# A change to a kernel

A Trainium2 kernel in Tile for eight cores. Each change is traced through the code before it is run; then its result is given, and at the end why.

## The inputs

From the reference program:

~~~python
D_MODEL = 1024
BATCH = 1
SEQ = 512
DEPTH = 1
CONV_DIM = 1024
CONV_WIDTH = 3
DIFF_HEADS = 8
DIFF_HEAD_DIM = 64
DIFF_V_DIM = 2 * DIFF_HEAD_DIM
Q_BLOCK = 128
N_BUCKETS = 32
MAX_DISTANCE = 128
MEM_LEN = 256
CROSS_HEADS = 4
CROSS_HEAD_DIM = D_MODEL // CROSS_HEADS
PEER_HEADS = 8
N_KEYS = 128
N_EXPERTS = N_KEYS * N_KEYS
PEER_TOPK = 16
PEER_DK = 256
PEER_DK_HALF = PEER_DK // 2
PEER_CHUNK = 128
IN_SPLITS = [CONV_DIM, CONV_DIM, CONV_DIM,
             DIFF_HEADS * 2 * DIFF_HEAD_DIM,
             DIFF_HEADS * 2 * DIFF_HEAD_DIM,
             DIFF_HEADS * DIFF_V_DIM,
             D_MODEL, D_MODEL]
IN_COLS = sum(IN_SPLITS)
kernel_name = "hybrid_conv_diffattn_peer_block"
~~~

The reference program's inputs, by name, type and shape, before any split over the cores:

~~~text
x: bfloat16 [1, 512, 1024]
mem: bfloat16 [1, 256, 1024]
norm_mix_g: bfloat16 [1, 1024]
w_in: bfloat16 [1, 1024, 8192]
conv_w: bfloat16 [1, 3, 1024]
w_conv_out: bfloat16 [1, 1024, 1024]
lambda_q1: bfloat16 [1, 64]
lambda_k1: bfloat16 [1, 64]
lambda_q2: bfloat16 [1, 64]
lambda_k2: bfloat16 [1, 64]
subln_g: bfloat16 [1, 128]
w_attn_out: bfloat16 [1, 1024, 1024]
w_mix_out: bfloat16 [1, 1024, 1024]
rel_bias: bfloat16 [32, 8]
norm_cross_g: bfloat16 [1, 1024]
norm_mem_g: bfloat16 [1, 1024]
w_cq: bfloat16 [1, 1024, 1024]
w_ckv: bfloat16 [1, 1024, 2048]
w_co: bfloat16 [1, 1024, 1024]
norm_ffn_g: bfloat16 [1, 1024]
w_pq: bfloat16 [1, 1024, 2048]
sub_keys: bfloat16 [1, 2, 8, 128, 128]
peer_u: bfloat16 [1, 16384, 1024]
peer_v: bfloat16 [1, 16384, 1024]
final_g: bfloat16 [1024]
~~~

## The kernel

This version passes the check below.

~~~python
import math
import numpy as np
import concourse.bass as bass
from concourse import mybir
BF = mybir.dt.bfloat16
F16 = mybir.dt.float16
F32 = mybir.dt.float32
U16 = mybir.dt.uint16
I32 = mybir.dt.int32
AF = mybir.ActivationFunctionType
ALU = mybir.AluOpType
AX = mybir.AxisListType
ALL = ("core_a", "core_b", "hbm")
GROUPS = [list(range(8))]
def input_shard_spec():
    return {
        "peer_u": (None, ALL, None),
        "peer_v": (None, ALL, None),
        "rel_bias": (None, ALL),
    }
def _bucket_table():
    d = np.arange(-127, 256)
    n = np.maximum(d, 0)
    nf = np.maximum(n, 1).astype(np.float32)
    large = 16 + (np.log(nf / np.float32(16)) / np.float32(math.log(8.0)) * np.float32(16)).astype(np.int32)
    large = np.minimum(large, 31)
    b = np.where(n < 16, n, large)
    oh = np.zeros((33, 383), np.float32)
    for m in range(383):
        if d[m] >= 0:
            oh[b[m], m] += 1.0
            oh[31, m] -= 1.0
        else:
            oh[32, m] = -1e30
    return oh
def kernel(tc, ins, outs):
    nc = tc.nc
    pid = nc.sync.partition_id()
    tok0 = pid * 64
    col0 = pid * 128
    out = outs[0][0]
    def act(o, i, f, **k):
        return nc.scalar.activation(o, i, f, **k)
    def tt(o, a, b, op, e=None):
        return (e or nc.vector).tensor_tensor(o, a, b, op)
    def stt(o, a, s, b, op0, op1, **k):
        return nc.vector.scalar_tensor_tensor(o, a, s, b, op0, op1, **k)
    def ts(o, a, s1, s2, op0, op1=None, e=None, **k):
        if op1 is None:
            return (e or nc.vector).tensor_scalar(o, a, s1, None, op0, **k)
        return (e or nc.vector).tensor_scalar(o, a, s1, s2, op0, op1, **k)
    mm = nc.tensor.matmul
    ident_np = nc.inline_tensor(np.eye(128, dtype=np.float32), name="c_ident")
    oh_np = nc.inline_tensor(_bucket_table(), name="c_oh")
    iota_np = nc.inline_tensor(np.tile(np.repeat(np.arange(128, dtype=np.float16), 16), (128, 1)), name="c_iota")
    slots = []
    for a in range(16):
        nb = 16 if a == 0 else 8 if a == 1 else 5 if a < 4 else 3 if a < 8 else 1
        slots += [(a, b) for b in range(nb)]
    NS = len(slots)
    slotid_np = nc.inline_tensor(np.tile(np.arange(NS, dtype=np.float32), (128, 1)), name="c_slot")
    fscr = nc.dram_tensor("fscr", [1, 384], F32)
    with tc.sbuf_pool(name="P", bufs=1) as P, tc.sbuf_pool(name="W", bufs=8) as W, tc.psum_pool(
        name="ps", bufs=1
    ) as PS:
        def pmm(shape=(128, 512), dt=F32, n="mm"):
            return PS.tile(list(shape), dt, name="mm", tag="mm", bufs=3)
        def ptp(shape, dt):
            return PS.tile(list(shape), dt, name="tp", tag="tp", bufs=2)
        def psm(shape, dt=F32):
            return PS.tile(list(shape), dt, name="sm", tag="sm", bufs=1)
        def pbig(shape, dt=F32):
            return PS.tile(list(shape), dt, name="bg", tag="bg", bufs=1)
        def w16(shape, dt=BF, n="w16"):
            return W.tile(list(shape), dt, name=n, tag="w16")
        pa_cm = tc.sbuf_pool(name="A", bufs=1)
        A = pa_cm.__enter__()
        def t2(shape, dt, n):
            return A.tile(list(shape), dt, name=n, tag="t2", bufs=6)
        ms_cm = tc.manual_schedule()
        ms_cm.__enter__()
        def gated(ins, dep):
            if dep is not None:
                tc.add_manual_dep(
                    ins.ins,
                    dep.ins.name,
                    mybir.DependencyInfo(mybir.DependencyClass.Sync, mybir.DependencyReason.DATA),
                    reason="load order",
                )
        warm = A.tile([128, 256], BF, name="warm")
        nc.vector.memset(warm[:], 0.0)
        wps = pbig((128, 256))
        for _ in range(18):
            mm(wps[:], warm[:, 0:128], warm[:], start=True, stop=True)
        identf = P.tile([128, 128], F32, name="identf")
        nc.gpsimd.dma_start(out=identf[:], in_=ident_np[:, :])
        gv0 = A.tile([8, 128], BF, name="gv0")
        nc.gpsimd.dma_start(out=gv0[:], in_=ins["norm_mix_g"][0].rearrange("(k p) -> k p", p=128))
        rb = A.tile([33, 1], BF, name="rb")
        nc.vector.memset(rb[:], 1.0)
        nc.gpsimd.dma_start(out=rb[0:32, :], in_=ins["rel_bias"][:, :])
        ohm = A.tile([33, 383], F32, name="ohm")
        nc.gpsimd.dma_start(out=ohm[:], in_=oh_np[:, :])
        xn = [t2([128, 1024], BF, "xn") for _ in range(4)]
        for h in (slice(0, 512), slice(512, 1024)):
            for tb in range(4):
                e = nc.sync if tb < 2 else nc.scalar
                e.dma_start(out=xn[tb][:, h], in_=ins["x"][0, tb * 128 : tb * 128 + 128, h])
        nc.scalar.preload_act_table_set("natural_log_exp_and_others")
        vecs = A.tile([48, 128], BF, name="vecs")
        nc.vector.memset(vecs[:], 0.0)
        for r, n in ((1, "norm_cross_g"), (2, "norm_mem_g"), (3, "norm_ffn_g")):
            nc.gpsimd.dma_start(out=vecs[r * 8 : r * 8 + 8, :], in_=ins[n][0].rearrange("(k p) -> k p", p=128))
        nc.gpsimd.dma_start(out=vecs[32:40, :], in_=ins["final_g"].rearrange("(k p) -> k p", p=128))
        nc.gpsimd.dma_start(out=vecs[40:41, :], in_=ins["subln_g"][:, :])
        for r, n in enumerate(["lambda_q1", "lambda_k1", "lambda_q2", "lambda_k2"]):
            nc.gpsimd.dma_start(out=vecs[44 + r : 45 + r, 0:64], in_=ins[n][:, :])
        onesf = P.tile([128, 128], F32, name="onesf")
        nc.vector.memset(onesf[:], 1.0)
        onesb = P.tile([128, 128], BF, name="onesb")
        nc.vector.memset(onesb[:], 1.0)
        epst = P.tile([128, 3], F32, name="epst")
        nc.vector.memset(epst[:, 0:1], 1e-6)
        nc.vector.memset(epst[:, 1:2], 1e-5)
        nc.vector.memset(epst[:, 2:3], -math.log(16.0))
        identb = P.tile([128, 128], BF, name="identb")
        identh = P.tile([128, 128], F16, name="identh")
        nc.vector.tensor_copy(identb[:], identf[:])
        nc.vector.tensor_copy(identh[:], identf[:])
        rbf = A.tile([33, 1], F32, name="rbf")
        nc.vector.tensor_copy(rbf[:], rb[:])
        w_in = w16([128, 8, 8, 128], n="w_in")
        wiv = ins["w_in"][0].rearrange("(k p) (s c) -> p s k c", p=128, s=8)
        def load_in(*ss):
            for s in ss:
                nc.sync.dma_start(out=w_in[:, s], in_=wiv[:, s, :, bass.ds(col0, 128)])
        load_in(3, 4, 5)
        frow = A.tile([1, 383], F32, name="frow")
        hank = A.tile([128, 256], F32, name="hank")
        memw = w16([128, 8192], n="memw")
        xhl = w16([128, 2, 8, 512], F16, n="xhl")
        xhi, xlo = xhl[:, 0], xhl[:, 1]
        def bias_row():
            fps = psm([1, 383])
            mm(fps[:], rbf[:], ohm[:], start=True, stop=True)
            nc.vector.tensor_copy(frow[:], fps[:])
            nc.sync.dma_start(out=fscr[:, 0:383], in_=frow[:])
            nc.sync.dma_start(out=hank[:], in_=bass.AP(fscr[:, :].tensor, 0, [[1, 128], [1, 256]]))
        def rstd_of(o, ss, n, eps):
            act(o, ss, AF.Ln, scale=1.0 / n, bias=epst[:, eps : eps + 1])
            act(o, o, AF.Exp, scale=-0.5)
        vt = P.tile([128, 48], F32, name="vt")
        gm1 = P.tile([128, 8], F32, name="gm1")
        tpv = ptp([128, 8], BF)
        nc.tensor.transpose(tpv[:], gv0[:], identb[0:8, 0:8])
        nc.vector.tensor_copy(gm1[:], tpv[:])
        def proj(s, p=None, lo=True, hi=True):
            p = p or pmm()
            for part, on in ((xhi, hi), (xlo, lo)):
                if on:
                    for k in range(8):
                        mm(
                            p[:],
                            w_in[:, s, k],
                            part[:, k],
                            start=(part is xhi and k == 0),
                            stop=(k == 7 and (part is xlo or not lo)),
                        )
            return p
        ssx = A.tile([128, 4], F32, name="ssx")
        rx = A.tile([128, 4], F32, name="rx")
        R = A.tile([128, 512], F32, name="R")
        R8 = A.tile([128, 512], F32, name="R8")
        R2 = A.tile([128, 512], F32, name="R2")
        def xsq(tb):
            jq = t2([128, 1024], BF, "jq")
            act(jq[:], xn[tb][:], AF.Square, accum_out=ssx[:, tb : tb + 1])
        pq_, pk_ = pmm(), pmm()
        tps_ = {}
        def x_t(k):
            tps_[k] = tp = ptp([128, 512], BF)
            for tb in range(4):
                nc.tensor.transpose(tp[:, tb * 128 : tb * 128 + 128], xn[tb][:, k * 128 : k * 128 + 128], identb[:])
            if k:
                for _ in range(2):
                    mm(wps[:], warm[:, 0:128], warm[:], start=True, stop=True)
        def x_hl(k):
            tp = tps_[k]
            act(xhi[:, k], tp[:], AF.Copy, scale=gm1[:, k : k + 1])
            stt(xlo[:, k], tp[:], gm1[:, k : k + 1], xhi[:, k], ALU.mult, ALU.subtract)
        def qk_hi(p, s_, k):
            mm(p[:], w_in[:, s_, k], xhi[:, k], start=(k == 0), stop=False)
        x_t(0)
        x_t(1)
        bias_row()
        for k in range(8):
            x_hl(k)
            if k < 6:
                x_t(k + 2)
            if k == 3:
                for kk in range(4):
                    qk_hi(pq_, 3, kk)
            if k > 3:
                qk_hi(pq_, 3, k)
        for k in range(8):
            qk_hi(pk_, 4, k)
        load_in(1, 2, 0, 6, 7)
        nc.sync.dma_start(out=vecs[41:44, :], in_=ins["conv_w"][0, :, bass.ds(col0, 128)])
        memh = memw[:].bitcast(F16)
        mn = memw[:, 0:2048].rearrange("p (k c) -> p k c", k=2)
        wkv = memw[:, 2048:4096].rearrange("p (s k c) -> p s k c", s=2, k=8)
        mhi = memh[:, 4096:6144].rearrange("p (k m) -> p k m", k=8)
        mlo = memh[:, 6144:8192].rearrange("p (k m) -> p k m", k=8)
        nc.sync.dma_start(out=mn, in_=ins["mem"][0].rearrange("(k p) c -> p k c", p=128))
        wkvv = ins["w_ckv"][0].rearrange("(k p) (s c) -> p s k c", p=128, s=2)
        for s in range(2):
            nc.sync.dma_start(out=wkv[:, s], in_=wkvv[:, s, :, bass.ds(col0, 128)])
        xo = A.tile([64, 1024], BF, name="xo")
        nc.sync.dma_start(out=xo[:], in_=ins["x"][0, bass.ds(tok0, 64), :])
        keysn = P.tile([128, 2, 128], BF, name="keysn")
        def neww():
            return w16([128, 8, 1024])
        def loadw(t, name, ks=range(0, 8, 2), dep=None, c0=0):
            v = ins[name][0].rearrange("(k p) c -> p k c", p=128)
            for k in ks:
                gated(nc.sync.dma_start(out=t[:, k : k + 2], in_=v[:, k : k + 2, c0 : c0 + 1024]), dep)
        wconv, wattn, wmix, wcq = (neww() for _ in range(4))
        loadw(wconv, "w_conv_out")
        loadw(wattn, "w_attn_out")
        loadw(wmix, "w_mix_out")
        kr = w16([128, 8192], F16)
        kva = kr[:, 0:6144].rearrange("p (r f) -> p r f", r=8)
        uview = ins["peer_u"][0].rearrange("(i p) d -> p i d", p=128)
        uns = []
        def uload(n, dep=None):
            for _ in range(n):
                un = P.tile([128, 1024], BF, name="un", bufs=4)
                gated(nc.sync.dma_start(out=un[:], in_=uview[:, len(uns), :]), dep)
                uns.append(un[:])
        for tb in range(4):
            xsq(tb)
        rstd_of(rx[:], ssx[:], 1024, 0)
        proj(3, pq_, hi=False)
        proj(4, pk_, hi=False)
        rps = psm([128, 512])
        for tb in range(4):
            dg = A.tile([128, 128], F32, name="dg", bufs=4)
            ts(dg[:], identf[:], rx[:, tb : tb + 1], None, ALU.mult)
            mm(rps[:, tb * 128 : tb * 128 + 128], onesf[:], dg[:], start=True, stop=True)
        vv = A.tile([128, 4, 128], F16, name="vv")
        pv_ = pmm((128, 4, 128))
        for tb in range(4):
            for k in range(8):
                mm(pv_[:, tb], xhi[:, k, tb * 128 : tb * 128 + 128], w_in[:, 5, k], start=(k == 0), stop=(k == 7))
        act(R8[:], rps[:], AF.Copy, scale=0.125)
        act(R[:], rps[:], AF.Copy)
        act(R2[:], R[:], AF.Square)
        def hilo(p, r, n):
            f = t2([128, 512], F32, n)
            hi = A.tile([128, 512], F16, name=n + "h")
            lo = A.tile([128, 512], F16, name=n + "l")
            tt(f[:], p[:], r[:], ALU.mult)
            act(hi[:], f[:], AF.Copy)
            tt(lo[:], f[:], hi[:], ALU.subtract)
            return hi, lo
        qh, ql = hilo(pq_, R8, "q")
        kh, kl = hilo(pk_, R, "k")
        for tb in range(4):
            act(vv[:, tb], pv_[:, tb], AF.Copy, scale=rx[:, tb : tb + 1])
        tpv = ptp([128, 48], BF)
        nc.tensor.transpose(tpv[:], vecs[:], identb[0:48, 0:48])
        nc.vector.tensor_copy(vt[:], tpv[:])
        gmix, gcr, gmem, gffn, gfin = (vt[:, 8 * i : 8 * i + 8] for i in range(5))
        subg = P.tile([128, 1], F32, name="subg")
        ts(subg[:], vt[:, 40:41], 0.8, None, ALU.mult)
        lp = P.tile([128, 2], F32, name="lp")
        tt(lp[:, 0:1], vt[:, 44:45], vt[:, 45:46], ALU.mult)
        tt(lp[:, 1:2], vt[:, 46:47], vt[:, 47:48], ALU.mult)
        lps = psm([128, 2])
        mm(lps[:], onesf[:], lp[:], start=True, stop=True)
        le = P.tile([128, 2], F32, name="le")
        act(le[:], lps[:], AF.Exp)
        nlam = P.tile([128, 1], F32, name="nlam")
        tt(nlam[:], le[:, 1:2], le[:, 0:1], ALU.subtract)
        ts(nlam[:], nlam[:], -0.2, None, ALU.add)
        DD = A.tile([128, 256], F32, name="DD")
        nc.vector.tensor_copy(DD[:], hank[:, ::-1])
        snz = P.tile([128, 8, 2, 64], F16, name="snz")
        sng = P.tile([128, 8, 2, 64], F32, name="sng")
        oT = P.tile([128, 512], F16, name="oT")
        rz_ = P.tile([128, 8, 2, 64], F16, name="rz_")
        ro = P.tile([128, 8, 64], F16, name="ro")
        rg = P.tile([128, 8, 2, 64], F32, name="rg")
        def send(cc_, sem, dst, src, pat, kind="rearrange"):
            inc = cc_.remote_dma_broadcast_einops(dst, src, remote_sem=sem, **{kind: pat})
            cc_.wait_inc(sem, inc, acquire=[dst])
        ab = {}
        def att_s(i):
            w = (i + 1) * 128
            S = pbig((128, 2, 512))
            qs = slice(i * 128, i * 128 + 128)
            for c in range(2):
                cs = slice(c * 64, c * 64 + 64)
                mm(S[:, c, 0:w], qh[cs, qs], kh[cs, 0:w], start=True, stop=False)
                mm(S[:, c, 0:w], qh[cs, qs], kl[cs, 0:w], start=False, stop=False)
                mm(S[:, c, 0:w], ql[cs, qs], kh[cs, 0:w], start=False, stop=True)
            if i == 0:
                tt(S[:, :, 0:128], S[:, :, 0:128], DD[:, 128:256].unsqueeze(1).to_broadcast([128, 2, 128]), ALU.add)
            else:
                tt(S[:, :, w - 256 : w], S[:, :, w - 256 : w], DD[:].unsqueeze(1).to_broadcast([128, 2, 256]), ALU.add)
            nm = A.tile([128, 2], F32, name="nm", bufs=2)
            nc.vector.tensor_reduce(nm[:], S[:, :, 0:w], AX.X, ALU.max, negate=True)
            pe = A.tile([128, 2, 512], F16, name="pe", bufs=2)
            z = A.tile([128, 2], F32, name="z", bufs=2)
            for c in range(2):
                act(pe[:, c, 0:w], S[:, c, 0:w], AF.Exp, bias=nm[:, c : c + 1], accum_out=z[:, c : c + 1])
            rz = A.tile([128, 3], F32, name="rz", bufs=2)
            nc.vector.reciprocal(rz[:, 0:2], z[:])
            tt(rz[:, 2:3], rz[:, 1:2], z[:, 0:1], ALU.mult)
            tt(rz[:, 2:3], rz[:, 2:3], nlam[:], ALU.mult)
            at = A.tile([128, 512], F16, name="at", bufs=2)
            stt(at[:, 0:w], pe[:, 1, 0:w], rz[:, 2:3], pe[:, 0, 0:w], ALU.mult, ALU.add)
            ab[i] = (at, rz)
        def att_p(i):
            at, rz = ab[i]
            tp = ptp([128, 4, 128], F16)
            for j in range(i + 1):
                nc.tensor.transpose(tp[:, j], at[:, j * 128 : j * 128 + 128], identh[:])
            aT = A.tile([128, 4, 128], F16, name="aT", bufs=2)
            act(aT[:, 0 : i + 1], tp[:, 0 : i + 1], AF.Copy)
            ab[i] = (aT, rz)
        def att_v(i):
            aT, rz = ab[i]
            po = psm([128, 128])
            for j in range(i + 1):
                mm(po[:], aT[:, j], vv[:, j], start=(j == 0), stop=(j == i))
            sso = A.tile([128, 1], F32, name="sso", bufs=2)
            jk = A.tile([128, 128], F32, name="jk", bufs=2)
            act(jk[:], po[:], AF.Square, scale=rz[:, 0:1], accum_out=sso[:])
            rstd_of(sso[:], sso[:], 128, 1)
            tt(sso[:], sso[:], rz[:, 0:1], ALU.mult)
            on = A.tile([128, 128], F16, name="on", bufs=2)
            ts(on[:], po[:], sso[:], None, ALU.mult)
            ab[i] = on
        def att_t(i):
            tp = ptp([128, 128], F16)
            nc.tensor.transpose(tp[:], ab[i][:], identh[:])
            return act(oT[:, i * 128 : i * 128 + 128], tp[:], AF.Copy, scale=subg[:])
        def bl(t):
            return t[:, 0:512].rearrange("p (s t) -> p s t", s=8)
        ssm = A.tile([128, 2], F32, name="ssm")
        rm = A.tile([128, 2], F32, name="rm")
        kvs = P.tile([128, 3, 256], F16, name="kvs")
        Rm = A.tile([128, 256], F32, name="Rm")
        def mem_stats():
            for tb in range(2):
                act(t2([128, 1024], BF, "jq")[:], mn[:, tb], AF.Square, accum_out=ssm[:, tb : tb + 1])
            rstd_of(rm[:], ssm[:], 1024, 0)
            rps = psm([128, 256])
            for tb in range(2):
                dg = A.tile([128, 128], F32, name="dg", bufs=4)
                ts(dg[:], identf[:], rm[:, tb : tb + 1], None, ALU.mult)
                mm(rps[:, tb * 128 : tb * 128 + 128], onesf[:], dg[:], start=True, stop=True)
            act(Rm[:], rps[:], AF.Copy)
        def mem_t(ks):
            for k in ks:
                tp = ptp([128, 256], BF)
                for tb in range(2):
                    nc.tensor.transpose(tp[:, tb * 128 : tb * 128 + 128], mn[:, tb, k * 128 : k * 128 + 128], identb[:])
                act(mhi[:, k], tp[:], AF.Copy, scale=gmem[:, k : k + 1])
                stt(mlo[:, k], tp[:], gmem[:, k : k + 1], mhi[:, k], ALU.mult, ALU.subtract)
        def mem_k():
            p = pmm((128, 256))
            for k in range(8):
                mm(p[:], wkv[:, 0, k], mhi[:, k], start=(k == 0), stop=False)
                mm(p[:], wkv[:, 0, k], mlo[:, k], start=False, stop=(k == 7))
            kf = A.tile([128, 256], F32, name="kf")
            tt(kf[:], p[:], Rm[:], ALU.mult)
            act(kvs[:, 0], kf[:], AF.Copy)
            tt(kvs[:, 1], kf[:], kvs[:, 0], ALU.subtract)
        def mem_v():
            p = pmm((128, 2, 128))
            for mt in range(2):
                ms = slice(mt * 128, mt * 128 + 128)
                for k in range(8):
                    mm(p[:, mt], mhi[:, k, ms], wkv[:, 1, k], start=(k == 0), stop=(k == 7))
            for mt in range(2):
                act(kvs[:, 2, mt * 128 : mt * 128 + 128], p[:, mt], AF.Copy, scale=rm[:, mt : mt + 1])
        mem_stats()
        ms_cm.__exit__(None, None, None)
        ET = mybir.EngineType
        ms_cm = tc.manual_schedule(engines={ET.PE, ET.SP, ET.Pool})
        ms_cm.__enter__()
        p = proj(1)
        with tc.high_priority():
            att_s(0)
        cc = t2([128, 512], F32, "cc")
        tt(cc[:], p[:], R2[:], ALU.mult)
        mem_t((0, 1))
        p = proj(2)
        att_p(0)
        with tc.high_priority():
            att_s(1)
        u = A.tile([128, 514], F32, name="u")
        nc.vector.memset(u[:, 0:2], 0.0)
        tt(u[:, 2:514], p[:], cc[:], ALU.mult)
        mem_t((2, 3))
        cv = t2([128, 512], F32, "cv")
        act(cv[:], u[:, 2:514], AF.Copy, scale=vt[:, 43:44])
        p = proj(0)
        att_v(0)
        with tc.high_priority():
            att_s(2)
        mem_t((4, 5))
        stt(cv[:], u[:, 1:513], vt[:, 42:43], cv[:], ALU.mult, ALU.add)
        stt(cv[:], u[:, 0:512], vt[:, 41:42], cv[:], ALU.mult, ALU.add)
        tt(cv[:], cv[:], R[:], ALU.mult)
        zz = t2([128, 512], F32, "zz")
        tt(zz[:], p[:], cv[:], ALU.mult)
        act(snz[:, :, 0, :], bl(zz), AF.Copy)
        g1 = tt(snz[:, :, 1, :], bl(zz), snz[:, :, 0, :], ALU.subtract)
        loadw(wcq, "w_cq", (0, 2, 4, 6), g1)
        uload(4)
        cx = tc.collective(replica_groups=GROUPS, shared_outs=[rz_[:], ro[:], rg[:], kva], sems=4)
        cc_ = cx.__enter__()
        sz, so, sg_, sk = cc_.sems
        send(cc_, sz, rz_[:].rearrange("p r i t -> p r (i t)"), snz[:].rearrange("p r i t -> p r (i t)"), "R p S f -> S p R f")
        def gate(g, p):
            gt = t2([128, 512], F32, "gt")
            first = tt(gt[:], p[:], R[:], ALU.mult)
            ts(gt[:], gt[:], -80.0, None, ALU.max)
            act(gt[:], gt[:], AF.Exp, scale=-1.0)
            act(gt[:], gt[:], AF.Ln, bias=onesf[:, 0:1])
            act(sng[:, :, g, :], bl(gt), AF.Exp, scale=-1.0)
            return first
        p = proj(6, lo=False)
        att_p(1)
        att_t(0)
        with tc.high_priority():
            att_s(3)
        mem_t((6, 7))
        gate(0, p)
        p = proj(7, lo=False)
        att_v(1)
        att_p(2)
        gate(1, p)
        send(cc_, sg_, rg[:].rearrange("p r i t -> p r (i t)"), sng[:].rearrange("p r i t -> p r (i t)"), "R p S f -> S p R f")
        mem_k()
        att_t(1)
        att_v(2)
        att_p(3)
        ms_cm.__exit__(None, None, None)
        ms_cm = tc.manual_schedule()
        ms_cm.__enter__()
        H0, H1 = range(0, 4), range(4, 8)
        def seg(ps, w, part, ks, first, last, cts=range(8), pos=None):
            for n, ct in enumerate(cts):
                o = ps[:, ct if pos is None else pos + n]
                for j, k in enumerate(ks):
                    mm(
                        o,
                        w[:, k, ct * 128 : ct * 128 + 128],
                        part[:, k],
                        start=(first and n == 0 and j == 0),
                        stop=(last and n == 7 and j == len(ks) - 1),
                    )
        py = pmm((128, 8, 64))
        seg(py, wconv, rz_[:, :, 0], H0, True, False)
        att_t(2)
        att_v(3)
        seg(py, wconv, rz_[:, :, 0], H1, False, False)
        mem_v()
        g1 = att_t(3)
        send(cc_, so, ro[:], oT[:].rearrange("p (s t) -> p s t", s=8), "R p S f -> S p R f")
        send(cc_, sk, kva, kvs[:].rearrange("p i m -> p (i m)"), "R p f -> S p R f", "repeat")
        cx.__exit__(None, None, None)
        tp = ptp([128, 8, 64], BF)
        for k in range(8):
            nc.tensor.transpose(tp[:, k], xo[:, k * 128 : k * 128 + 128], identb[0:64, 0:64])
        xoT = P.tile([128, 8, 64], BF, name="xoT")
        act(xoT[:], tp[:], AF.Copy)
        seg(py, wconv, rz_[:, :, 1], H0, False, False)
        seg(py, wconv, rz_[:, :, 1], H1, False, True)
        pa_cm.__exit__(None, None, None)
        C_cm = tc.sbuf_pool(name="C", bufs=1, reuse_waits="tile")
        C = C_cm.__enter__()
        def c2(n, dt=F32, shape=(128, 8, 64)):
            return C.tile(list(shape), dt, name=n, tag="c2", bufs=5)
        def c1(n, dt=F16, shape=(128, 8, 64)):
            return C.tile(list(shape), dt, name=n, tag="c1", bufs=6)
        wco, una = neww(), neww()
        wpq = C.tile([128, 8, 256], BF, name="wpq")
        loadw(wco, "w_co", dep=g1)
        nc.sync.dma_start(
            out=keysn[:],
            in_=ins["sub_keys"][0][:, bass.ds(pid, 1)].rearrange("c h n d -> (h n) c d"),
        )
        nc.sync.dma_start(
            out=wpq[:],
            in_=ins["w_pq"][0].rearrange("(k p) c -> p k c", p=128)[:, :, bass.ds(pid * 256, 256)],
        )
        for n in range(0, 8, 2):
            nc.sync.dma_start(out=una[:, n : n + 2], in_=uview[:, 4 + n : 6 + n, :])
        uns += [una[:, n] for n in range(8)]
        hfa = C.tile([128, 8, 8, 64], F16, name="hfa")
        hx = tc.collective(replica_groups=GROUPS, shared_outs=[hfa[:]], sems=1)
        hc_ = hx.__enter__()
        UT = [w16([128, 8, 8, 128]), w16([128, 8, 8, 128])]
        udone = [0]
        def utr(n, e=None, more=False):
            for _ in range(n):
                i = udone[0]
                if i == 16:
                    return
                udone[0] += 1
                tp = pmm((128, 8, 128), BF) if more and i % 5 > 1 else ptp([128, 8, 128], BF)
                for k in range(8):
                    nc.tensor.transpose(tp[:, k], uns[i][:, k * 128 : k * 128 + 128], identb[:])
                if e == "act" or (e is None and i % 2):
                    act(UT[i // 8][:, i % 8], tp[:], AF.Copy)
                else:
                    nc.vector.tensor_copy(UT[i // 8][:, i % 8], tp[:])
        def lin2(ps, w, hi, lo, first=True, mid=None):
            seg(ps, w, hi, H0, first, False)
            seg(ps, w, hi, H1, False, lo is None)
            if mid:
                mid()
            if lo is not None:
                seg(ps, w, lo, H0, False, False)
                seg(ps, w, lo, H1, False, True)
        def b8(v, n=8):
            return v.unsqueeze(1).to_broadcast([128, n, 64])
        def b64(v):
            return v.unsqueeze(2).to_broadcast([128, v.shape[1], 64])
        def halves():
            return (slice(0, 4), slice(4, 8))
        def split(f, n, outh=None):
            hi = c1(n + "h")
            lo = c1(n + "l")
            return hi, lo
        def sqsum(px):
            sq = c1("sq", BF)
            for h in halves():
                act(sq[:, h], px[:, h], AF.Square)
            def mid():
                ss = psm([128, 64])
                for k in range(8):
                    mm(ss[:], onesb[:], sq[:, k], start=(k == 0), stop=(k == 7))
                mid.ss = ss
            return mid
        pz = pmm((128, 8, 64))
        lin2(pz, wattn, ro, None)
        m1 = c2("m1")
        m2 = c2("m2")
        mgh = c1("mgh")
        mgl = c1("mgl")
        for h in halves():
            tt(m1[:, h], py[:, h], rg[:, h, 0], ALU.mult)
        for h in halves():
            tt(m2[:, h], pz[:, h], rg[:, h, 1], ALU.mult)
            tt(mgh[:, h], m1[:, h], m2[:, h], ALU.add)
        for h in halves():
            tt(m1[:, h], m1[:, h], m2[:, h], ALU.add)
            tt(mgl[:, h], m1[:, h], mgh[:, h], ALU.subtract)
        px1 = pmm((128, 8, 64))
        mm(px1[:], identb[:], xoT[:], start=True, stop=False)
        lin2(px1, wmix, mgh, mgl, first=False)
        hcf = c2("hcf")
        hch = c1("hch")
        hcl = c1("hcl")
        for h in halves():
            tt(hch[:, h], px1[:, h], b64(gcr[:, h]), ALU.mult)
        for h in halves():
            tt(hcf[:, h], px1[:, h], b64(gcr[:, h]), ALU.mult)
            tt(hcl[:, h], hcf[:, h], hch[:, h], ALU.subtract)
        mid = sqsum(px1)
        utr(1, "act")
        x1s = c2("x1s")
        act(x1s[:], px1[:], AF.Copy)
        rc = C.tile([128, 64], F32, name="rc")
        def mid_c():
            mid()
            act(rc[:], mid.ss[:], AF.Ln, scale=1.0 / 1024, bias=epst[:, 0:1])
            act(rc[:], rc[:], AF.Exp, scale=-0.5, bias=epst[:, 2:3])
        pcq = pmm((128, 8, 64))
        lin2(pcq, wcq, hch, hcl, mid=mid_c)
        cqf = c2("cqf")
        cqh = c1("cqh")
        cql = c1("cql")
        for h in halves():
            tt(cqh[:, h], pcq[:, h], b8(rc[:], 4), ALU.mult)
        for h in halves():
            tt(cqf[:, h], pcq[:, h], b8(rc[:], 4), ALU.mult)
            tt(cql[:, h], cqf[:, h], cqh[:, h], ALU.subtract)
        utr(1, "act")
        Sx = [pmm((128, 256)), pbig((128, 256))]
        ex = c2("ex", F32, (128, 2, 256))
        pxn = c1("pxn", F16, (128, 2, 256))
        px2 = pmm((128, 8, 64))
        for hl in range(2):
            for hp in range(2):
                o = Sx[hl][hp * 64 : hp * 64 + 64]
                n = 0
                for qq, ko in ((cqh, 0), (cqh, 1), (cql, 0)):
                    for kk in range(2):
                        kt = 4 * hl + 2 * hp + kk
                        mm(o, qq[:, kt], kva[:, kt, ko * 256 : ko * 256 + 256], start=(n == 0), stop=(n == 5))
                        n += 1
            nmx = C.tile([128, 1], F32, name="nmx", bufs=2)
            nc.vector.tensor_reduce(nmx[:], Sx[hl][:], AX.X, ALU.max, negate=True)
            zx = C.tile([128, 1], F32, name="zx", bufs=2)
            act(ex[:, hl], Sx[hl][:], AF.Exp, bias=nmx[:], accum_out=zx[:])
            nc.vector.reciprocal(zx[:], zx[:])
            ts(pxn[:, hl], ex[:, hl], zx[:], None, ALU.mult)
        coT = c1("coT")
        pT = c1("pT", F16, (128, 2, 2, 128))
        pco = pmm((128, 8, 64))
        def xpt(hl):
            tp = ptp([128, 2, 128], F16)
            for mt in range(2):
                nc.tensor.transpose(tp[:, mt], pxn[:, hl, mt * 128 : mt * 128 + 128], identh[:])
            act(pT[:, hl], tp[:], AF.Copy)
        def xpv(hl):
            for hp in range(2):
                for dt in range(2):
                    kt = 4 * hl + 2 * hp + dt
                    for mt in range(2):
                        mm(
                            pco[:, kt],
                            kva[:, kt, 512 + mt * 128 : 512 + mt * 128 + 128],
                            pT[:, hl, mt, hp * 64 : hp * 64 + 64],
                            start=(mt == 0),
                            stop=(mt == 1),
                        )
            nc.vector.tensor_copy(coT[:, 4 * hl : 4 * hl + 4], pco[:, 4 * hl : 4 * hl + 4])
        keysT = C.tile([128, 2, 128], BF, name="keysT")
        mm(px2[:], identf[:], x1s[:], start=True, stop=False)
        utr(1, "act")
        xpt(0)
        uload(4)
        utr(1, "dve")
        xpv(0)
        xpt(1)
        utr(1, "dve")
        xpv(1)
        seg(px2, wco, coT, H0, False, False)
        seg(px2, wco, coT, H1, False, True)
        xg = c2("xg")
        mid = sqsum(px2)
        for h in halves():
            tt(xg[:, h], px2[:, h], b64(gffn[:, h]), ALU.mult)
        tp = ptp([128, 2, 128], BF)
        for c in range(2):
            nc.tensor.transpose(tp[:, c], keysn[:, c], identb[:])
        nc.vector.tensor_copy(keysT[:], tp[:])
        x2s = P.tile([128, 8, 64], F32, name="x2s")
        hfh = c1("hfh")
        rf = C.tile([128, 64], F32, name="rf")
        mid()
        rstd_of(rf[:], mid.ss[:], 1024, 0)
        for h in halves():
            tt(hfh[:, h], xg[:, h], b8(rf[:], 4), ALU.mult)
        hfd = hfa[:].rearrange("p r k t -> p r (k t)")
        hinc = hc_.remote_dma_broadcast_einops(
            hfd, hfh[:].rearrange("p k t -> p (k t)"), remote_sem=hc_.sems[0], repeat="R p f -> S p R f"
        )
        hc_.wait_inc(hc_.sems[0], hinc, acquire=[hfd])
        hx.__exit__(None, None, None)
        act(x2s[:], px2[:], AF.Copy)
        utr(16, more=True)
        actt = w16([128, 16, 512])
        qf = C.tile([128, 4, 2, 128], F16, name="qf")
        sc = C.tile([128, 8, 128], F32, name="sc")
        def query(q):
            p = pmm((128, 2, 128))
            for c in range(2):
                for k in range(8):
                    mm(
                        p[:, c],
                        wpq[:, k, c * 128 : c * 128 + 128],
                        hfa[:, :, k, q * 16 : q * 16 + 16],
                        start=(k == 0),
                        stop=(k == 7),
                    )
            return act(qf[:, q], p[:], AF.Copy)
        def scores(q):
            p = psm((128, 2, 128))
            for c in range(2):
                mm(p[:, c], qf[:, q, c], keysT[:, c], start=True, stop=True)
            act(sc[:, 2 * q : 2 * q + 2], p[:], AF.Copy)
        v16 = C.tile([128, 8, 16], F32, name="v16")
        i16 = C.tile([128, 8, 16], U16, name="i16")
        def top_keys(g0):
            gs = (g0, g0 + 1)
            s2 = [C.tile([128, 128], F32, name="s2", bufs=4) for _ in gs]
            for g in gs:
                nc.vector.max(v16[:, g, 0:8], sc[:, g])
            for n, g in enumerate(gs):
                nc.vector.match_replace(s2[n][:], v16[:, g, 0:8], sc[:, g], -3.0e38)
            for n, g in enumerate(gs):
                nc.vector.max(v16[:, g, 8:16], s2[n][:])
            for n, g in enumerate(gs):
                nc.vector.max_index(i16[:, g, 0:8], v16[:, g, 0:8], sc[:, g])
                nc.vector.max_index(i16[:, g, 8:16], v16[:, g, 8:16], s2[n][:])
        last_act = [None]
        def umm(lo, hi):
            for i in range(lo, hi):
                p = pmm((128, 4, 8, 16))
                for k in range(8):
                    mm(
                        p[:],
                        UT[i // 8][:, i % 8, k],
                        hfa[:, :, k, :].rearrange("p r (q t) -> p q r t", q=4),
                        start=(k == 0),
                        stop=(k == 7),
                    )
                last_act[0] = act(actt[:, i], p[:].rearrange("p q r t -> p (q r t)"), AF.Gelu)
        v4 = v16[:].rearrange("p (h c) k -> p h c k", c=2)
        i4 = C.tile([128, 4, 2, 16], F32, name="i4")
        cand = C.tile([128, 4, NS], F32, name="cand")
        ce = C.tile([128, 4, NS], F32, name="ce")
        tsv = C.tile([128, 4, 16], F32, name="tsv")
        tci = C.tile([128, 4, 16], U16, name="tci")
        sg = C.tile([128, 4, 16], F32, name="sg")
        ebase = C.tile([128, 16], F32, name="ebase")
        nc.vector.memset(ebase[:], math.e)
        tcf = C.tile([128, 4, 16], F32, name="tcf")
        sel = C.tile([128, 4, 16], F32, name="sel")
        zs = C.tile([128, 4], F32, name="zs")
        selh = C.tile([128, 4, 16, 3], F16, name="selh")
        seli = C.tile([128, 4, 3, 16], I32, name="seli")
        selr = C.tile([64, 8, 48], F16, name="selr")
        selT = C.tile([128, 3, 64], F16, name="selT")
        def top_pairs(pr):
            qs = slice(pr * 2, pr * 2 + 2)
            nc.vector.tensor_copy(i4[:, qs], i16[:].rearrange("p (h c) k -> p h c k", c=2)[:, qs])
            ts(i4[:, qs, 0], i4[:, qs, 0], 128.0, None, ALU.mult)
            off = 0
            for a0, na, nb in ((0, 1, 16), (1, 1, 8), (2, 2, 5), (4, 4, 3), (8, 8, 1)):
                def sl(t):
                    return t[:, qs, off : off + na * nb].rearrange("p h (a b) -> p h a b", b=nb)
                def av(t):
                    return t[:, qs, 0, a0 : a0 + na].unsqueeze(3).to_broadcast([128, 2, na, nb])
                def bv(t):
                    return t[:, qs, 1, 0:nb].unsqueeze(2).to_broadcast([128, 2, na, nb])
                tt(sl(cand), av(v4), bv(v4), ALU.add)
                tt(sl(ce), av(i4), bv(i4), ALU.add)
                off += na * nb
            hs = (pr * 2, pr * 2 + 1)
            s3 = {h: C.tile([128, NS], F32, name="s3", bufs=2) for h in hs}
            for h in hs:
                nc.vector.max(tsv[:, h, 0:8], cand[:, h])
            for h in hs:
                nc.vector.match_replace(s3[h][:], tsv[:, h, 0:8], cand[:, h], -3.0e38)
            for h in hs:
                nc.vector.max(tsv[:, h, 8:16], s3[h][:])
            for h in hs:
                nc.vector.max_index(tci[:, h, 0:8], tsv[:, h, 0:8], cand[:, h])
                nc.vector.max_index(tci[:, h, 8:16], tsv[:, h, 8:16], s3[h][:])
            tt(sg[:, qs], tsv[:, qs], tsv[:, qs, 0:1].to_broadcast([128, 2, 16]), ALU.subtract)
            tt(sg[:, qs], ebase[:].unsqueeze(1).to_broadcast([128, 2, 16]), sg[:, qs], ALU.pow, nc.gpsimd)
            nc.vector.tensor_copy(tcf[:, qs], tci[:, qs])
            for h in hs:
                for k in range(16):
                    jk2 = C.tile([128, NS], F32, name="jk2", bufs=6)
                    stt(
                        jk2[:],
                        slot[:],
                        tcf[:, h, k : k + 1],
                        ce[:, h],
                        ALU.is_equal,
                        ALU.mult,
                        accum_out=sel[:, h, k : k + 1],
                    )
            nc.vector.tensor_reduce(zs[:, qs], sg[:, qs], AX.X, ALU.add)
            nc.vector.reciprocal(zs[:, qs], zs[:, qs])
            tt(selh[:, qs, :, 2], sg[:, qs], zs[:, qs].unsqueeze(2).to_broadcast([128, 2, 16]), ALU.mult)
            nc.vector.tensor_copy(seli[:, qs, 0], sel[:, qs])
            ts(seli[:, qs, 1], seli[:, qs, 0], 7, None, ALU.logical_shift_right)
            ts(seli[:, qs, 2], seli[:, qs, 0], 127, None, ALU.bitwise_and)
            nc.vector.tensor_copy(selh[:, qs, :, 0:2].rearrange("p q k j -> p q j k"), seli[:, qs, 1:3])
        Grecv = w16([128, 4, 8, 16, 16])
        gx = tc.collective(replica_groups=GROUPS, shared_outs=[Grecv[:], selr[:]], sems=6)
        gc_ = gx.__enter__()
        def sel_send(pr):
            send(
                gc_,
                gc_.sems[4 + pr],
                selr[pr * 32 : pr * 32 + 32],
                selh[:, 2 * pr : 2 * pr + 2].rearrange("p q k j -> p q (k j)"),
                "R (S t) q f -> S (q t) R f",
            )
        def sel_t(pr):
            ps_ = slice(pr * 32, pr * 32 + 32)
            tps = ptp([128, 3, 32], F16)
            sv = selr[:].rearrange("p r (k j) -> p (r k) j", j=3)
            for j in range(3):
                nc.tensor.transpose(tps[:, j], sv[ps_, :, j], identh[ps_, ps_])
            act(selT[:, :, ps_], tps[:], AF.Copy)
        ohb = w16([128, 2, 2, 128, 16], F16)
        Gown = w16([128, 4, 8, 16, 16])
        yw = w16([128, 2, 4, 8, 128])
        fa = w16([128, 8, 1024])
        def onehots(q):
            o = ohb[:, q % 2]
            qs = slice(q * 16, q * 16 + 16)
            for j in range(2):
                tt(o[:, j], iota[:], selT[:, j, qs].unsqueeze(1).to_broadcast([128, 128, 16]), ALU.is_equal)
            tt(o[:, 0], o[:, 0], selT[:, 2, qs].unsqueeze(1).to_broadcast([128, 128, 16]), ALU.mult)
        def gmm(q):
            o = ohb[:, q % 2]
            for t0, n, pg in ((0, 4, None), (4, 4, None), (8, 8, None)):
                pg = pbig((128, n, 128)) if n == 8 else ptp((128, n, 128), F32)
                for r in range(n):
                    t = t0 + r
                    mm(pg[:, r], o[:, 1, :, t], o[:, 0, :, t], start=True, stop=True)
                act(
                    Gown[:, q].rearrange("p c i t -> p (c i) t")[:, :, t0 : t0 + n],
                    pg[:].rearrange("p q e -> p e q"),
                    AF.Copy,
                )
        def wmul(q, i0=0, i1=16):
            a3 = actt[:, i0:i1, q * 128 : q * 128 + 128].rearrange("p i (r t) -> p i r t", r=8)
            tt(a3, a3, Grecv[:, q, :, i0:i1].rearrange("p r i t -> p i r t"), ALU.mult)
        def vmm(q, half, mid=None):
            p = pmm((128, 4, 128))
            for d in range(4):
                if mid and d == 2:
                    mid()
                dt = half * 4 + d
                for i in range(16):
                    mm(
                        p[:, d],
                        V2[i // 8][:, i % 8, dt * 128 : dt * 128 + 128],
                        actt[:, i, q * 128 : q * 128 + 128],
                        start=(i == 0),
                        stop=(i == 15),
                    )
            o = yw[:, 0, q].rearrange("p s (d t) -> p d s t", d=8)[:, half * 4 : half * 4 + 4]
            pv = p[:].rearrange("p d (s t) -> p d s t", s=8)
            nc.vector.tensor_copy(o[:, 0:2], pv[:, 0:2])
            act(o[:, 2:4], pv[:, 2:4], AF.Copy)
        def gsend(q):
            send(
                gc_,
                gc_.sems[q],
                Grecv[:, q].rearrange("p r i t -> p r (i t)"),
                Gown[:, q].rearrange("p c i t -> p c (i t)"),
                "R p S f -> S p R f",
            )
        gq = query(0)
        slot = C.tile([128, NS], F32, name="slot")
        nc.sync.dma_start(out=slot[:], in_=slotid_np[:, :])
        iota = C.tile([128, 128, 16], F16, name="iota")
        gated(nc.sync.dma_start(out=iota[:].rearrange("p i t -> p (i t)"), in_=iota_np[:, :]), gq)
        V2 = []
        vview = ins["peer_v"][0].rearrange("(i p) d -> p i d", p=128)
        for half in range(2):
            t = w16([128, 8, 1024])
            for k in range(0, 8, 2):
                gated(nc.sync.dma_start(out=t[:, k : k + 2], in_=vview[:, half * 8 + k : half * 8 + k + 2, :]), gq)
            V2.append(t)
        query(1)
        scores(0)
        query(2)
        scores(1)
        query(3)
        scores(2)
        scores(3)
        top_keys(0)
        top_keys(2)
        top_pairs(0)
        sel_send(0)
        umm(0, 7)
        top_keys(4)
        top_keys(6)
        sel_t(0)
        onehots(0)
        onehots(1)
        umm(7, 9)
        gmm(0)
        gsend(0)
        umm(9, 11)
        gmm(1)
        gsend(1)
        top_pairs(1)
        sel_send(1)
        umm(11, 16)
        nc.scalar.preload_act_table_set("natural_log_exp_and_others")
        wmul(0, 0, 8)
        wmul(0, 8, 14)
        wmul(0, 14, 16)
        sel_t(1)
        onehots(2)
        vmm(0, 0)
        gmm(2)
        gsend(2)
        wmul(1)
        onehots(3)
        vmm(0, 1)
        def ysend(q):
            send(yc, yc.sems[q], yw[:, 1, q], yw[:, 0, q], "R p S f -> S p R f")
        fn = c2("fn", BF, (128, 1024))
        oview = out.rearrange("(r q t) d -> q t r d", r=8, q=4)
        fs = {}
        def fin_a(q):
            qs = slice(q * 16, q * 16 + 16)
            py = psm([128, 8, 16])
            mm(py[:], identf[:], x2s[:, :, qs], start=True, stop=False)
            for r in range(8):
                mm(py[:], identb[:], yw[:, 1, q, r], start=False, stop=(r == 7))
            sq = C.tile([128, 8, 16], BF, name="sqf", bufs=2)
            act(sq[:], py[:], AF.Square)
            xf = C.tile([128, 8, 16], F16, name="xf", bufs=2)
            tt(xf[:], py[:], gfin.unsqueeze(2).to_broadcast([128, 8, 16]), ALU.mult)
            fs[q] = sq, xf
        def fin_b(q):
            sq, xf = fs[q]
            ps_ = slice(q * 32, q * 32 + 16)
            ss = psm([16, 1])
            for k in range(8):
                mm(ss[:], sq[:, k], onesb[:, 0:1], start=(k == 0), stop=(k == 7))
            r = C.tile([16, 1], F32, name="rfin", bufs=2)
            act(r[:], ss[:], AF.Ln, scale=1.0 / 1024, bias=epst[0:16, 0:1])
            act(r[:], r[:], AF.Exp, scale=-0.5)
            tp = ptp([16, 8, 128], F16)
            for k in range(8):
                nc.tensor.transpose(tp[:, k], xf[:, k], identh[:])
            tv = tp[:].rearrange("p k d -> p (k d)")
            act(fn[ps_, 0:448], tv[:, 0:448], AF.Copy, scale=r[:])
            ts(fn[ps_, 448:1024], tv[:, 448:1024], r[:], None, ALU.mult)
            send(yc, yc.sems[4 + q], fa[ps_], fn[ps_], "R p f -> S p R f", kind="repeat")
            nc.sync.dma_start(out=oview[q], in_=fa[ps_])
        vmm(1, 0)
        gmm(3)
        gsend(3)
        wmul(2)
        gx.__exit__(None, None, None)
        yx = tc.collective(replica_groups=GROUPS, shared_outs=[yw[:, 1], fa[:]], sems=8)
        yc = yx.__enter__()
        ysend(0)
        vmm(1, 1)
        wmul(3)
        ysend(1)
        fin_a(0)
        vmm(2, 0)
        fin_b(0)
        vmm(2, 1)
        ysend(2)
        fin_a(1)
        vmm(3, 0)
        fin_b(1)
        vmm(3, 1, lambda: fin_a(2))
        ysend(3)
        fin_b(2)
        fin_a(3)
        fin_b(3)
        yx.__exit__(None, None, None)
        ms_cm.__exit__(None, None, None)
        C_cm.__exit__(None, None, None)
~~~

## The check

Each version is built for the chip and then run in the instruction-level simulator with its race detector on. The run must end, and the outputs must be finite and agree with the reference within bounds. A version can fail by a data race, a semaphore race, a deadlock, NaN or inf, wrong values, a read of memory that it has not written, or a refusal by the build. The simulator fills memory that was never written with NaN and refuses most reads of bytes that still belong to an earlier tile. Tile gives a tile its slot at its first write; tiles of one tag take their slots in the order in which the code first writes them, while other ready work may be reordered; a deadlock over slots is found when the kernel is built.

## Change 1, to the kernel above

~~~diff
--- before.py
+++ after.py
@@ -780,7 +780,11 @@
             ts(seli[:, qs, 2], seli[:, qs, 0], 127, None, ALU.bitwise_and)
             nc.vector.tensor_copy(selh[:, qs, :, 0:2].rearrange("p q k j -> p q j k"), seli[:, qs, 1:3])
         Grecv = w16([128, 4, 8, 16, 16])
-        gx = tc.collective(replica_groups=GROUPS, shared_outs=[Grecv[:], selr[:]], sems=6)
+        ohb = w16([128, 2, 2, 128, 16], F16)
+        Gown = w16([128, 4, 8, 16, 16])
+        yw = w16([128, 2, 4, 8, 128])
+        fa = w16([128, 8, 1024])
+        gx = tc.collective(replica_groups=GROUPS, shared_outs=[Grecv[:], selr[:], yw[:, 1], fa[:]], sems=14)
         gc_ = gx.__enter__()
         def sel_send(pr):
             send(
@@ -797,10 +801,6 @@
             for j in range(3):
                 nc.tensor.transpose(tps[:, j], sv[ps_, :, j], identh[ps_, ps_])
             act(selT[:, :, ps_], tps[:], AF.Copy)
-        ohb = w16([128, 2, 2, 128, 16], F16)
-        Gown = w16([128, 4, 8, 16, 16])
-        yw = w16([128, 2, 4, 8, 128])
-        fa = w16([128, 8, 1024])
         def onehots(q):
             o = ohb[:, q % 2]
             qs = slice(q * 16, q * 16 + 16)
@@ -893,13 +893,13 @@
         sel_t(1)
         onehots(2)
         vmm(0, 0)
-        gmm(2)
-        gsend(2)
         wmul(1)
         onehots(3)
         vmm(0, 1)
+        gmm(2)
+        gsend(2)
         def ysend(q):
-            send(yc, yc.sems[q], yw[:, 1, q], yw[:, 0, q], "R p S f -> S p R f")
+            send(gc_, gc_.sems[6 + q], yw[:, 1, q], yw[:, 0, q], "R p S f -> S p R f")
         fn = c2("fn", BF, (128, 1024))
         oview = out.rearrange("(r q t) d -> q t r d", r=8, q=4)
         fs = {}
@@ -929,15 +929,12 @@
             tv = tp[:].rearrange("p k d -> p (k d)")
             act(fn[ps_, 0:448], tv[:, 0:448], AF.Copy, scale=r[:])
             ts(fn[ps_, 448:1024], tv[:, 448:1024], r[:], None, ALU.mult)
-            send(yc, yc.sems[4 + q], fa[ps_], fn[ps_], "R p f -> S p R f", kind="repeat")
+            send(gc_, gc_.sems[10 + q], fa[ps_], fn[ps_], "R p f -> S p R f", kind="repeat")
             nc.sync.dma_start(out=oview[q], in_=fa[ps_])
         vmm(1, 0)
         gmm(3)
         gsend(3)
         wmul(2)
-        gx.__exit__(None, None, None)
-        yx = tc.collective(replica_groups=GROUPS, shared_outs=[yw[:, 1], fa[:]], sems=8)
-        yc = yx.__enter__()
         ysend(0)
         vmm(1, 1)
         wmul(3)
@@ -955,6 +952,6 @@
         fin_b(2)
         fin_a(3)
         fin_b(3)
-        yx.__exit__(None, None, None)
+        gx.__exit__(None, None, None)
         ms_cm.__exit__(None, None, None)
         C_cm.__exit__(None, None, None)
~~~

### Trace

1. The hunks, in order.
- Hunks 1 and 2 move the `w16` calls for `ohb`, `Gown`, `yw`, `fa` above the collective. `gx` now shares `yw[:, 1]` and `fa[:]` as well, with `sems=14`.
- Hunk 3 moves `gmm(2)`, `gsend(2)` behind `wmul(1)`, `onehots(3)`, `vmm(0, 1)`. `ysend` uses `gc_.sems[6 + q]`.
- Hunk 4: `fin_b` uses `gc_.sems[10 + q]`. The exit of `gx` and the entry of `yx` between `wmul(2)` and `ysend(0)` go.
- Hunk 5: `gx` exits at the end in place of `yx`.

2. Semaphore indices. `gsend` uses 0..3, `sel_send` 4 and 5, `ysend` 6..9, `fin_b` 10..13. That is 14 distinct indices, each with one send, under `sems=14`. No two sends share a semaphore, so this closes.

3. Does moving `gmm(2)` behind `onehots(3)` overwrite its operand? `o = ohb[:, q % 2]`: `gmm(2)` reads half 0, written by `onehots(2)`. `onehots(3)` writes half 1, last read by `gmm(1)`, which stays earlier. `gmm(3)` still follows `onehots(3)`. Half 0 is intact, so this closes.

4. Do `wmul(1)` and `vmm(0, 1)` need anything of `gmm(2)`? `wmul(1)` reads `Grecv[:, 1]`, received by `gsend(1)`. `vmm(0, 1)` reads `actt` columns 0:128, multiplied in `wmul(0, ...)`. `wmul(2)` reads `Grecv[:, 2]`, and `gsend(2)` still precedes it. This closes.

5. Slots of tag `w16`: `W` has `bufs=8`. Moving a `tile()` call alone takes no slot. But a tile in `shared_outs` is a landing area that peers write once this core reports ready, so entering the collective has to own it. The passing code enters `yx` only beside `ysend(0)`. The printed lines do not contain the body of `tc.collective`; the count below takes the claim to be at entry.

6. Which tiles are alive at the entry of `gx`? `w_in`, `memw`, `xhl`, `wconv`, `wattn`, `wmix`, `wcq`, `kr` and `wco` have had their last reads (`kva` in `xpv`, `wco` in `seg(px2, ...)`). `una` ends with `utr(16, more=True)`. `UT[0]` and `UT[1]` remain, read by `umm`. Two slots are held.

7. Count for the passing order: UT0, UT1, `Grecv`, two `V2` halves, `actt` make 6. `ohb` at `onehots(0)` makes 7, `Gown` at `gmm(0)` makes 8. `yw` is first written by `vmm(0, 0)`, after `umm(11, 16)` has ended both UT tiles, and `fa` comes still later. It fits exactly.

8. Count after the change: UT0, UT1, `Grecv`, `yw`, `fa`, two `V2` halves, `actt` make 8 before `ohb` is written. Does `onehots(0)` hang? It needs UT0's slot, whose last read is `umm` with i = 7, in `umm(7, 9)`. TensorE reaches that after `umm(0, 7)` and `sel_t(0)`, neither of which needs `ohb`; ScalarE empties the `mm` tiles. VectorE merely waits, and `ohb` takes UT0's slot. This one resolves if each engine advances separately.

9. `Gown` comes next. Its first write is the `act(Gown[:, q]...)` of `gmm(0)`, and the only tile due to end is UT1, last read at i = 15 in `umm(11, 16)`. Under `ms_cm = tc.manual_schedule()` without an engine list, code order governs every engine.
- ScalarE stands at the first `Gown` copy of `gmm(0)`, waiting for UT1.
- TensorE issues `gmm(0)` into two `tp` tiles and the `bg` tile, then `umm(9, 11)` into `mm` tiles (three slots; the Gelu copies are behind ScalarE).
- `gmm(1)` then wants `ptp` with `bufs=2`; both tiles hold `gmm(0)` results that only the blocked ScalarE copies drain.
- `umm(11, 16)` is behind `gmm(1)` on TensorE, so UT1 never ends.

The cycle is `Gown` slot, UT1, `umm` 15, `gmm(1)`, `tp` slot, `Gown` copy.

10. Could another tile free a slot? `V2` is read by `vmm` up to q = 3, `actt` likewise, `Grecv` by `wmul(3)`, `yw` and `fa` to the end, `ohb` to `gmm(3)`. None ends before `Gown`. Even if ScalarE's order were loosened, more `umm` work would still lie behind `gmm(1)`, whose operands on VectorE are ready but whose `tp` tiles need `Gown` written.

11. Remaining places: `send` for `fa[ps_]` and the output DMA keep `acquire=[dst]`; `yw[:, 1, q]` is read by `fin_a(q)` after `ysend(q)`. No fault there.

12. Weighing: semaphores and moved reads close. Ten `w16` tiles now want eight slots at `gmm(0)`, and the wait closes on itself on every schedule in code order. The forecast is a deadlock over slots, found at the build; the doubt left is whether entry really claims `yw` and `fa`.

Verdict before the run: it deadlocks (chance of passing: 12 in 100).

### Result

The version deadlocked.

~~~text
concourse.bass_interp.DeadlockException: Deadlock detected!
Tile w16_1705 (needed by I-2066, InstActivation from kernel.py::43) is waiting for a slot of tag 'w16' (without tag= or offset=, a tile's tag is its name) of pool 'W' (bufs=8); all of that tag's slots are held by w16_1683, w16_1703, w16_1704, w16_1706, w16_1707, w16_1732, w16_1737, w16_976.
Tile tp_2105 (needed by I-2106, InstMatmult from kernel.py::816) is waiting for a slot of tag 'tp' (without tag= or offset=, a tile's tag is its name) of pool 'ps' (bufs=2); all of that tag's slots are held by tp_2061, tp_2067.
If the tiles on a line above must be live at the same time, raise bufs= for their tag or give some of them another tag.
Core 0, ins I-2072, InstActivation from kernel.py::43 deadlocked waiting for instruction I-2066, InstActivation from kernel.py::43 to start in instruction I-2072
Core 0, ins I-2082, InstActivation from kernel.py::43 deadlocked waiting for instruction I-2072, InstActivation from kernel.py::43 to start in instruction I-2082
Core 0, ins I-2083, InstRemoteDMABroadcastHostgenTriggerAnt from kernel.py::295 deadlocked waiting for instruction I-2082, InstActivation from kernel.py::43 to complete in instruction I-2083
Core 0, ins I-2083, InstRemoteDMABroadcastHostgenTriggerAnt from kernel.py::295 deadlocked waiting for instruction I-2066, InstActivation from kernel.py::43 to complete in instruction I-2083
Core 0, ins I-2084, InstRemoteWaitInc from kernel.py::296 deadlocked waiting for instruction I-2083, InstRemoteDMABroadcastHostgenTriggerAnt from kernel.py::295 to complete in instruction I-2084
Core 0, ins I-2107, InstMatmult from kernel.py::816 deadlocked waiting for instruction I-2106, InstMatmult from kernel.py::816 to start in instruction I-2107
Core 0, ins I-2108, InstMa
~~~

## Trying a fix

Step 9 found this fault: `w16_1705`, needed by I-2066, is likely `Gown`, and `tp_2105` at I-2106 is likely `gmm(1)`'s third tile request. The repair can finish `UT[1]` before `gmm(0)`, keeping one collective and the later `gmm(2)`.

~~~diff
--- before.py
+++ after.py
@@ -878,13 +878,11 @@
         onehots(0)
         onehots(1)
-        umm(7, 9)
+        umm(7, 16)
         gmm(0)
         gsend(0)
-        umm(9, 11)
         gmm(1)
         gsend(1)
         top_pairs(1)
         sel_send(1)
-        umm(11, 16)
         nc.scalar.preload_act_table_set("natural_log_exp_and_others")
         wmul(0, 0, 8)
~~~

All reads of `UT[1]` now precede `gmm(0)` on TensorE, and their Gelu copies precede the `Gown` copies on ScalarE. `Grecv`, `yw`, `fa`, two `V2` halves, `actt`, `ohb` and `Gown` make exactly eight. `umm(7, 16)` needs only `mm` tiles, `UT`, `hfa` and `actt`. The remaining risk is a fault of the merged collective with 14 semaphores that the deadlock hid; each send still has its own index, so passing is likely. Chance of passing: 84 in 100.

The patched version passed the check.

The pass confirms that ending `UT[1]` before `gmm(0)` clears the deadlock, and no second fault shows; the patched version was not run on a chip. "`gmm(1)`'s third tile request" is false: it is the first there, and the third `tp` request counted from `gmm(0)`. The patch cures the fault and gives up `umm` work between `gmm(0)`, `gmm(1)` and after `sel_send(1)`. A second collective opened after `umm(11, 16)` is another place, at the cost of the merge.

## Why change 1 failed

A shared output holds its slot from the entry of its collective, or from its first write if that comes earlier, and any tile keeps its slot until its last use. Under manual order, the last readers of a tile due to end must therefore not stand behind the writer that waits for its slot. In the original kernel the late entry of `yx`, past `umm(11, 16)`, kept `yw` and `fa` out of the count while `UT[1]` was still needed.

On a chip. The build stops while the instructions are being ordered, so no program exists and nothing reaches a chip.

The trace in hindsight. The forecast of the trace was right, and step 9 decided it.

Step 12 is false in "Ten `w16` tiles now want eight slots at `gmm(0)`". `UT[0]` has ended by then, as step 8 found, so nine want eight. Step 7 makes the same miscount for the passing order in "`Gown` at `gmm(0)` makes 8". With `UT[0]` ended, `Gown` makes seven, and eight are reached only when `fa` joins after both `UT` tiles have ended.

Step 5 took it as a claim that entry owns the shared tiles, because the body of `tc.collective` is not printed. The holder list settles it: `yw` and `fa` hold slots before any printed write to them. Step 8's conditional, that `ohb` gets the slot of `UT[0]`, is settled too, since `ohb` is a holder and one `UT` tile is left.

The trace named no second fault, and the patched version, which keeps one collective with `sems=14` and the later `gmm(2)`, showed none.

To carry over. When a tile is added to the `shared_outs` of a collective that opens earlier, count its slot as taken from that entry, and recount the tag at each later first write under manual order. If the tag is full there, check whether the last reader of the tile due to end stands behind the blocked writer, on its own engine or through another engine and another tag, as `umm(11, 16)` did through `gmm(1)` and its `tp` tile.
